# A change to a kernel

A Trainium2 kernel in raw Bass. Each change is traced through the code before it is run; then its result is given, and at the end why.

## The inputs

From the reference program:

~~~python
D_MODEL = 1024
BATCH = 1
SEQ = 512
DEPTH = 2
N_HEADS = 16
N_KV_HEADS = 2
HEAD_DIM = 64
GROUP = N_HEADS // N_KV_HEADS
ROT_DIM = HEAD_DIM // 4
ROPE_THETA = 500000.0
WINDOW = 128
BLOCK = 128
CONV_CH = D_MODEL // 2
CONV_WIDTH = 31
D_FF = -(-(8 * D_MODEL) // (3 * 256)) * 256
EPS = 1e-6
Q_W = N_HEADS * HEAD_DIM
KV_W = N_KV_HEADS * HEAD_DIM
IN_W = Q_W + 2 * KV_W + 2 * CONV_CH + 2 * D_MODEL
SPLITS = tuple(int(s) for s in np.cumsum([Q_W, KV_W, KV_W, CONV_CH, CONV_CH, D_MODEL])[:])
DEPTH_2 = 1
EXPAND = 2
D_MIX = EXPAND * D_MODEL
D_SSD = D_MIX // 2
D_SB = D_MIX - D_SSD
N_SSD_HEADS = D_SSD // HEAD_DIM
N_SB_HEADS = D_SB // HEAD_DIM
SSD_GROUPS = 2
SSD_STATE = 128
CONV_WIDTH_2 = 4
D_CONV = D_SSD + 2 * SSD_GROUPS * SSD_STATE
SSD_CHUNK = 128
SB_BLOCK = 128
D_FF_2 = -(-8 * D_MODEL // (3 * 256)) * 256
N_MOD = 6
IN_SPLITS = [int(s) for s in np.cumsum([D_SSD, D_CONV, N_SSD_HEADS, D_SB, D_SB])]
D_IN_PROJ = IN_SPLITS[-1] + D_SB
def setup_inputs(seed=0):
    out = dict(first_inputs(seed))
    for name, value in second_inputs(seed + 1).items():
        if name != "x":
            out[name + "_2"] = value
    return out
def setup_inputs(seed=0):
    import zlib
    import numpy as np
    out = dict(_drawn_inputs(seed))
    spreads = {}
    factors = {'norm_mix': 4.391,
     'q_norm': 8.0,
     'k_norm': 8.0,
     'sinks': 8.0,
     'conv_b': 2.93,
     'conv_ln_g': 5.027,
     'conv_ln_b': 5.571,
     'norm_ffn': 2.827,
     'b_ada_2': 5.878,
     'norm1_w_2': 8.0,
     'conv_b_2': 64.0,
     'd_skip_2': 200.0,
     'ssd_norm_w_2': 173.07,
     'q_norm_w_2': 80.627,
     'k_norm_w_2': 86.918,
     'norm2_w_2': 22.727}
    for name, (base, spread) in spreads.items():
        noise = np.random.default_rng([zlib.crc32(name.encode()), seed]).standard_normal(out[name].shape)
        drawn = base * np.exp(spread * noise) if base else spread * noise
        out[name] = __import__('jax').numpy.asarray(drawn.astype(out[name].dtype))
    for name, factor in factors.items():
        out[name] = (out[name] * factor).astype(out[name].dtype)
    return out
~~~

## The kernel

This version passes the check below. Parts that the changes do not touch are left out, as marked.

~~~python
import concourse.bass as bass
from concourse import mybir
from contextlib import ExitStack
F32, F32R, BF16, I32 = mybir.dt.float32, mybir.dt.float32r, mybir.dt.bfloat16, mybir.dt.int32
ACT, ALU = mybir.ActivationFunctionType, mybir.AluOpType
AX = mybir.AxisListType
P, T, D = 128, 512, 1024
KT = D // P
BLK = T // P
DEPTH = 2
HD, NH = 64, 16
FT = 22
# ... lines 13 to 15 left out
RW, RR = 4, 2
# ... lines 17 to 22 left out
    at, out = 0, {}
# ... lines 24 to 27 left out
LAYER_PARAMS, LAYER_COLS = columns([("norm_mix", KT), ("norm_ffn", KT), ("qk_gain", 9), ("sink", NH),
# ... lines 29 to 31 left out
                                ("conv_b", XT), ("dt_bias", 1), ("a_log", 1), ("d_skip", KT), ("ssd_norm", KT),
                                ("q_gain", 1), ("k_gain", 1)])
# ... lines 34 to 40 stand in the diff
            return on.enter_context(nc.sbuf_tensor(name, shape, dt))
        def stage(name):
            return ctx.enter_context(nc.semaphore(name))
        x = sb("x", [P, KT, T])
        with ExitStack() as region:
# ... lines 46 to 50 left out
        tmp = sb("tmp", [P, 6, T])
        par, cst = sb("par", [P, N_PARAMS]), sb("cst", [P, N_CONSTS])
# ... lines 53 to 59 stand in the diff
        small = sb("small", [P, 3])
        eps, q_gain, neg_a = small[:, 0:1], small[:, 1:2], small[:, 2:3]
        neg_sink = sb("neg_sink", [P, NH])
# ... lines 63 to 66 left out
        with ExitStack() as region:
# ... lines 68 to 86 left out
        with ExitStack() as region:
# ... lines 88 to 92 left out
            with ExitStack() as before_heads:
# ... lines 94 to 97 left out
                to_end, whole = sb("to_end", [P, BLK, NH], F32, before_heads), sb("whole", [P, BLK, NH], F32, before_heads)
            sb("under_v2", [P, BLK, D], F32, region)
            acs_t = sb("acs_t", [P, T], F32, region)
# ... lines 101 to 108 stand in the diff
            v2 = sb("v2", [P, BLK, D], F32, region)
            ls1 = sb("ls1", [P, 1280], F32, region)
        bank = ctx.enter_context(nc.psum_tensor("bank", [P, 8, T], F32))
# ... lines 112 to 126 left out
        sq_ready, sq_used = stage("sq_ready"), stage("sq_used")
        root_ready, rstd_ready = stage("root_ready"), stage("rstd_ready")
# ... lines 129 to 141 left out
        act_linked, dve_linked = stage("act_linked"), stage("dve_linked")
# ... lines 143 to 148 left out
        cb_ready, cb_out, bn_turned, bn_out = (stage(n) for n in ("cb_ready", "cb_out", "bn_turned", "bn_out"))
        xs_turned, xg_ready, xd_ready, state_ready, state_out = (stage(n) for n in ("xs_turned", "xg_ready", "xd_ready", "state_ready", "state_out"))
# ... lines 151 to 160 stand in the diff
        conv_summed, ln_summed = stage("conv_summed"), stage("ln_summed")
        rms_spread, scaled = stage("rms_spread"), stage("scaled")
# ... lines 163 to 166 left out
        ssd_added = stage("ssd_added")
        def par_l(l, name, j=0, n=1):
            at = l * LAYER_COLS + LAYER_PARAMS[name][0] + j
            return par[:, at:at + n]
        def par_m(name, j=0, n=1, rows=P):
            at = DEPTH * LAYER_COLS + MIX_PARAMS[name][0] + j
            return par[0:rows, at:at + n]
        def cst_of(name):
            at, n = CONSTS[name]
            return cst[:, at:at + n]
# ... lines 177 to 183 stand in the diff
        M_SWAP = [11, 14, 17, 19, 21, 23, 25, 27]
        EARLY_GATES = 3
        CO_FROM = 16 - EARLY_GATES
        ROOTS = 5
        KSUM, QSUM = 4, 16
        CB, MB, SB, RB = C_BLOCK2, DEPTH * M_LAYER, DEPTH * SQ_LAYER, ROOTS * DEPTH
        M_XBC, M_DT, M_Z, M_SQ, M_OUT = 0, 12, 13, 21, 37
        S_NORM1, S_SSD, S_HEADS, S_NORM2 = 0, 8, 16, 32
# ... lines 192 to 196 left out
        PAIRS = NH // 2
        def ssd_tile_after(t, i):
            n = SSD_FIRST * KT + SSD_STEP * t + i + 1
            return n // KT - 1 if n % KT == 0 else None
        v_tmp = [root, rstd]
# ... lines 202 to 207 stand in the diff
        @block.sync
        def _(sp):
            sp.dma_start(par[:, :], params).then_inc(params_in, 16)
            sp.dma_start(raw[:, 0, :], stream[0]).then_inc(raw_in[0], 16)
            first = CONSTS["keep"][0]
            sp.dma_start(cst[:, 0:first], consts[:, 0:first]).then_inc(consts_in, 16)
            sp.dma_start(raw[:, 1, :], stream[1]).then_inc(raw_in[1], 16)
            sp.dma_start(cst[:, first:], consts[:, first:]).then_inc(tables_in, 16)
            sp.dma_start(tmp[:, 4:6, :].rearrange("p a t -> p (a t)")[:, 0:5 * P], masks).then_inc(masks_in, 16)
            passes = (N_CHUNKS - RR) // RR
            with sp.Fori(0, passes) as i:
                for s in range(RR):
                    sp.wait_ge(lo_ready, i * RR + (s + 1))
                    sp.dma_start(raw[:, s, :], stream[bass.ds(i * RR + (s + RR), 1)].rearrange("a p n -> p (a n)")).then_inc(raw_in[s], 16)
            for c in range((passes + 1) * RR, N_CHUNKS):
                sp.wait_ge(lo_ready, c - RR + 1)
                sp.dma_start(raw[:, c % RR, :], stream[c]).then_inc(raw_in[c % RR], 16)
            for t in range(KT):
                sp.wait_ge(x_new, XN + 8 + t + 1)
                sp.dma_start(out_t[:, t, :], x[:, t, :]).then_inc(stored, 16)
            sp.wait_ge(stored, 16 * KT)
        @block.gpsimd
        def _(pool):
# ... lines 231 to 246 left out
            def tap(l, j):
# ... lines 248 to 255 left out
                if j == TAPS - 1:
                    pool.wait_ge(pool_linked, added)
                    nc.gpsimd.tensor_scalar(acc, acc, 0.5, par_l(l, "conv_b"), ALU.mult, ALU.add).then_inc(pool_conv, 1)
# ... lines 259 to 274 left out
        def _(act):
            links = [0]
            def link(instruction):
                links[0] += 1
                instruction.then_inc(act_linked, 1)
                act.wait_ge(act_linked, links[0])
# ... lines 281 to 291 left out
            def square(item, src):
                if item >= 2:
                    act.wait_ge(sq_used, item - 1)
                af(tmp[:, item % 2, :], src, ACT.Square).then_inc(sq_ready, 1)
            def root_of(item, dst, src, mean):
                act.wait_ge(sq_used, item)
                af(dst, src, ACT.Sqrt, bias=eps[0:src.shape[0], :], scale=mean).then_inc(root_ready, 1)
            def root_of_sum(n):
                act.wait_ge(sum_ready, n)
                if n <= N1:
                    af(root[:, :], bank[:, 4, :], ACT.Sqrt, bias=eps[:, :], scale=1.0 / D).then_inc(root_ready, 1)
                else:
                    af(rms[:, :], bank[:, 4, 0:BLK], ACT.Sqrt, bias=eps[:, :], scale=1.0 / D).then_inc(root_ready, 1)
            for j in range(4):
                act.dma_start(x[:, 2 * j:2 * j + 2, :], x_t[:, 2 * j:2 * j + 2, :]).then_inc(x_in[j], 16)
# ... lines 307 to 310 left out
            for l in range(DEPTH):
                c0, m0, s0 = l * C_LAYER, l * M_LAYER, l * SQ_LAYER
                for t in range(KT):
# ... lines 314 to 318 left out
                    af(hh[:, t, :], x[:, t, :], ACT.Copy, scale=par_l(l, "norm_mix", t)).then_inc(hh_ready, 1)
# ... lines 320 to 322 left out
                for t in range(CT):
                    round_chunk(c0 + C_U + 2 * t + RW)
                    act.wait_ge(lin_free, m0 + M_U + 2 * t + 1)
                    af(tmp[:, 2 + t % 2, :], tmp[:, 2 + t % 2, :], ACT.Tanh, scale=0.5).then_inc(half_tanh, 1)
# ... lines 327 to 339 left out
                act.wait_ge(sq_used, s0 + SQ_QK + 9)
                for n in range(BLK):
                    last = af(q_root[:, n * NH:n * NH + NH], bank[:, 4, QSUM + n * NH:QSUM + n * NH + NH], ACT.Sqrt, bias=q_floor[:, n:n + 1])
                last.then_inc(root_ready, 1)
                def gate(g):
# ... lines 345 to 347 left out
                    af(th[:, 1 - g // 8, g % 8, :], tmp[:, 2 + g % 2, :], ACT.Tanh, scale=0.5).then_inc(gate_tanh, 1)
# ... lines 349 to 351 left out
                def exps(g):
# ... lines 353 to 358 left out
                    for i in range(4):
                        kv, at = i // 2, n * NH + 2 * (2 * j + i % 2) + i // 2
                        af(prob[:, g % 2, i, lo:], bank[:, b + kv, (i % 2) * 2 * P + lo:(i % 2 + 1) * 2 * P], ACT.Exp,
                           bias=neg_max[:, g % 2, i:i + 1], scale=q_scale[:, at:at + 1], accum_out=den[:, g % 2, i:i + 1])
                    act.wait_ge(max_ready, 2 * (16 * l + g) + 2)
                    af(sink_exp[:, g % 2, :], sink_arg[:, g % 2, :], ACT.Exp).then_inc(exp_ready, 1)
                def merged_hi(m):
                    act.wait_ge(merged, KT * l + m + 1)
                    af(mh[:, m, :], tmp[:, 4 + m % 2, :], ACT.Copy, scale=0.5).then_inc(mh_ready, 1)
# ... lines 368 to 371 left out
                for g in range(16):
# ... lines 373 to 385 left out
                    if g == 9:
                        act.wait_ge(var_out, l + 1)
                        af(root[:, :], tmp[:, 5, :], ACT.Sqrt).then_inc(root_ready, 1)
                    if g == 11:
                        for t in range(CT):
                            act.wait_ge(conv_normed, CT * l + t + 1)
                            af(conv[:, t, :], conv[:, t, :], ACT.Silu, bias=par_l(l, "ln_b", t), scale=par_l(l, "ln_g", t)).then_inc(silu_ready, 1)
# ... lines 393 to 409 left out
                for t in range(KT):
# ... lines 411 to 414 left out
                    af(hh[:, t, :], x[:, t, :], ACT.Copy, scale=par_l(l, "norm_ffn", t)).then_inc(hh_ready, 1)
# ... lines 416 to 427 left out
                def load_ada(a):
                    if a >= 2:
                        act.wait_ge(ada_used, 24 * l + a - 1)
                    act.dma_start(ada_w[:, a % 2, :], ada[24 * l + a]).then_inc(ada_in[a % 2], 16)
# ... lines 432 to 438 left out
            def scaled_tiles(nu, shift):
                n = nu - N1
                def scale(t):
# ... lines 442 to 444 left out
                    af(tmp[:, 4 + t % 2, :], tmp[:, 2 + t % 2, :], ACT.Identity,
                       bias=mod[:, shift + t:shift + t + 1], scale=mod_gain[:, n, t:t + 1]).then_inc(scaled, 1)
# ... lines 447 to 460 left out
            for i in range(XT):
# ... lines 462 to 464 left out
                af(xc[:, i, :], xc[:, i, :], ACT.Silu, bias=par_m("conv_b", i)).then_inc(xc_ready, 1)
# ... lines 466 to 469 left out
            af(acs_t[:, :], acs_t[:, :], ACT.Ln, bias=1.0).then_inc(dt_log, 1)
# ... lines 471 to 484 left out
            def copy_v(t):
                act.wait_ge(used, CB + B_V + t + 1)
                if t >= 2:
                    act.wait_ge(v2_turned, t - 1)
                af(v_tmp[t % 2][:, :], bank[:, 6, :], ACT.Copy).then_inc(v2_copied, 1)
                round_chunk(CB + B_V + t + RW)
            def put_v(t):
                act.wait_ge(v2_turned, t + 1)
                af(v2[:, :, t * P:t * P + P], bank[:, 7, :].rearrange("p (a b) -> p a b", a=BLK), ACT.Copy).then_inc(v2_out, 1)
            for t in range(KT):
# ... lines 495 to 502 left out
                if t:
# ... lines 504 to 507 left out
                    square(SB + S_SSD + t - 1, z[:, t - 1, :])
            copy_v(KT - 1)
            act.wait_ge(y_out, KT)
            square(SB + S_SSD + KT - 1, z[:, KT - 1, :])
            put_v(KT - 1)
# ... lines 513 to 530 stand in the diff
            def heads_out(t):
                act.wait_ge(o_ready, t + 1)
                af(hh[:, t, :], bank[:, 7, :], ACT.Copy).then_inc(oh_ready, 1)
            for t in range(PAIRS):
                for e in range(2):
                    act.wait_ge(abs_ready, 2 * t + e + 1)
                    af(log1p[e], log1p[e], ACT.Exp, scale=-1.0).then_inc(log_exp, 1)
                for e in range(2):
                    act.wait_ge(log_exp, 2 * t + e + 1)
                    af(log1p[e], log1p[e], ACT.Ln, bias=1.0).then_inc(log1p_ready, 1)
# ... lines 541 to 573 left out
        def _(dve):
            links = [0]
            tt, ts, stt = nc.vector.tensor_tensor, nc.vector.tensor_scalar, nc.vector.scalar_tensor_tensor
            roots = [0]
            def link(instruction):
                links[0] += 1
                instruction.then_inc(dve_linked, 1)
                dve.wait_ge(dve_linked, links[0])
            def invert(dst, src):
                roots[0] += 1
                dve.wait_ge(root_ready, roots[0])
                nc.vector.reciprocal(dst, src).then_inc(rstd_ready, 1)
                dve.wait_ge(rstd_ready, roots[0])
            def add_square(item, t):
# ... lines 588 to 590 left out
                if t == 1:
                    tt(root[:, :], tmp[:, item % 2, :], tmp[:, 1 - item % 2, :], ALU.add).then_inc(sq_used, 2)
                else:
                    dve.wait_ge(sq_used, item + t)
                    tt(root[:, :], root[:, :], tmp[:, (item + t) % 2, :], ALU.add).then_inc(sq_used, 1)
            nc.vector.memset(eps[:, :], EPS).then_inc(eps_ready, 1)
            dve.wait_ge(params_in, 16)
            for l in range(DEPTH):
                c0, m0 = l * C_LAYER, l * M_LAYER
                def gained_rest(nu, t, gain):
                    dve.wait_ge(hh_ready, 8 * nu + t + 1)
                    stt(hl[:, t, :], x[:, t, :], gain, hh[:, t, :].bitcast(F32), ALU.mult, ALU.subtract).then_inc(hl_ready, 1)
# ... lines 603 to 606 left out
                def modulation():
                    dve.wait_ge(mod_sum, l + 1)
                    tt(mod[:, 24 * l:24 * l + 24], bank[:, 0, 0:24], par_m("b_ada", 24 * l, 24), ALU.add).then_inc(mod_ready, 1)
# ... lines 610 to 624 left out
                def taps(n):
                    for t, j in own[tapped[0]:tapped[0] + n]:
# ... lines 627 to 631 left out
                        if j == TAPS - 1:
                            ts(conv[:, t, :], acc, 0.5, par_l(l, "conv_b", t), ALU.mult, ALU.add).then_inc(conv_ready, 1)
                    tapped[0] += n
                for t in range(CT):
# ... lines 636 to 639 left out
                    tt(tmp[:, 2 + t % 2, :], bank[:, ma % 4, :], rstd[:, :], ALU.mult).then_inc(lin_free, 1)
# ... lines 641 to 646 left out
                    tt(tmp[:, 5, :], bank[:, (ma + 1) % 4, :], rstd[:, :], ALU.mult).then_inc(lin_free, 1)
                    dve.wait_ge(half_tanh, CT * l + t + 1)
                    dve.wait_ge(lin_free, m0 + ma + 2)
                    stt(glu[:, t, TAPS - 1:], tmp[:, 2 + t % 2, :], 1.0, tmp[:, 5, :], ALU.add, ALU.mult).then_inc(glu_ready, 1)
# ... lines 651 to 653 left out
                tt(k[:, :], bank[:, M_K % 4, :], rstd[:, :], ALU.mult).then_inc(lin_free, 1)
# ... lines 655 to 660 left out
                for t in range(KT):
# ... lines 662 to 664 left out
                    gain = par_l(l, "qk_gain", 1 + t)
                    stt(tmp[:, 4 + t % 2, :], bank[:, M_Q[t] % 4, :], gain, sin, ALU.mult, ALU.mult)
                    stt(q[:, t, :], bank[:, M_Q[t] % 4, :], gain, cos, ALU.mult, ALU.mult).then_inc(lin_free, 1)
                    if t:
                        turned_q(t - 1)
                    if t == 1:
                        invert(k_rstd[:, :], k_root[:, :])
                        nc.vector.tensor_copy(tmp[:, 2, :].rearrange("p (a b) -> p a b", b=HD), k_rstd[:, :].unsqueeze(2).to_broadcast([P, 2 * BLK, HD])).then_inc(k_wide, 1)
                        dve.wait_ge(k_spread, l + 1)
                        dve.wait_ge(lin_free, m0 + M_K + 1)
                        stt(k[:, :], k[:, :], par_l(l, "qk_gain", 0), bank[:, M_KSPREAD % 4, :], ALU.mult, ALU.mult).then_inc(lin_free, 1)
                    if t == 2:
# ... lines 677 to 679 left out
                        tt(k[:, :], k[:, :], tmp[:, 3, :], ALU.add).then_inc(k_ready, 1)
                    taps(TAPS_Q[t])
                dve.wait_ge(used, c0 + C_V + 1)
                tt(v_t[:, :], bank[:, M_V % 4, :], rstd[:, :], ALU.mult).then_inc(lin_free, 1)
                turned_q(KT - 1)
                taps(5)
                def gate(g, b):
# ... lines 687 to 689 left out
                    tt(tmp[:, 2 + g % 2, :], bank[:, b, :], rstd[:, :], ALU.mult).then_inc(gate_free, 1)
# ... lines 691 to 700 left out
                def maxima(g):
# ... lines 702 to 711 left out
                    tt(pairs_of(sink_arg[:, s, :]), of_heads(par_l(l, "sink", 0, NH)), pairs_of(neg_max[:, s, :]), ALU.add).then_inc(max_ready, 1)
# ... lines 713 to 806 left out
                for t in range(KT):
                    dve.wait_ge(used, c0 + C_WO + t + 1)
                    tt(x[:, t, :], x[:, t, :], bank[:, t % 4, :], ALU.add).then_inc(x_new, 1)
# ... lines 810 to 816 left out
                with dve.Fori(0, FT // 2) as i:
                    for p in range(2):
# ... lines 819 to 822 left out
                        tt(tmp[:, 2 + p, :], bank[:, b, :], rstd[:, :], ALU.mult).then_inc(lin_free, 1)
                        dve.wait_ge(used, i * 4 + (cg + 2 * p + 2))
                        tt(tmp[:, 4 + p, :], bank[:, b + 1, :] if b < 3 else bank[:, 0, :], rstd[:, :], ALU.mult).then_inc(lin_free, 1)
# ... lines 826 to 831 left out
                for a in range(24):
                    j, kk = a // KT, a % KT
                    dve.wait_ge(ada_in[a % 2], 16 * (12 * l + a // 2 + 1))
                    w, c_k, acc = ada_w[:, a % 2, :], cond[:, kk:kk + 1], ada_acc[:, j, :]
                    if kk:
                        stt(acc, w, c_k, acc, ALU.mult, ALU.add).then_inc(ada_used, 1)
# ... lines 838 to 840 left out
                for t in range(KT):
# ... lines 842 to 845 left out
                    tt(x[:, t, :], x[:, t, :], bank[:, t, :], ALU.add).then_inc(x_new, 1)
# ... lines 847 to 856 left out
            def scaled_tiles(nu, shift, half):
                n = nu - N1
                link(stt(mod_gain[:, n, :], mod[:, shift + 8:shift + 16], 1.0, par_m(half, 0, KT), ALU.add, ALU.mult))
                ts(q_gain[:, :], par_m("q_gain"), HD ** -0.5, None, ALU.mult).then_inc(mod_ready, 1)
# ... lines 861 to 888 left out
            ts(dt_t[:, :], bank[:, (MB + M_DT) % 4, :], par_m("dt_bias"), None, ALU.add).then_inc(lin_free, 1)
# ... lines 890 to 899 left out
            nc.vector.tensor_copy(dt_acs[:, :, :, :].rearrange("p a b c -> p (a b c)"), bank[:, 4, 0:2 * BLK * NH]).then_inc(dt_acs_ready, 1)
# ... lines 901 to 903 left out
            tt(to_end[:, :, :].rearrange("p a b -> p (a b)"), bank[:, 5, 0:BLK * NH], acs_n.rearrange("p a b -> p (a b)"), ALU.subtract).then_inc(end_diff, 1)
            for g in range(2):
                dve.wait_ge(cb_ready, g + 1)
                tt(cb[:, g, :].rearrange("p (a b) -> p a b", a=BLK), bank[:, 6, :].rearrange("p (a b) -> p a b", a=BLK) if g == 0 else bank[:, 7, :].rearrange("p (a b) -> p a b", a=BLK),
                                 keep.unsqueeze(1).to_broadcast([P, BLK, P]), ALU.mult).then_inc(cb_out, 1)
            for u in range(8):
                b, hf = u // 2, u % 2
                dve.wait_ge(xs_turned, u + 1)
                tt(xg[:, b, hf * T:hf * T + T].rearrange("p (a b) -> p a b", b=HD),
                                   bank[:, 4 + u % 4, :].rearrange("p (a b) -> p a b", b=HD),
                                   dt_n[:, b, 8 * hf:8 * hf + 8].unsqueeze(2).to_broadcast([P, 8, HD]), ALU.mult).then_inc(xg_ready, 1)
# ... lines 915 to 918 left out
            for b in range(3):
# ... lines 920 to 926 left out
                else:
                    dve.wait_ge(state_out, b)
                    link(tt(heads_of(carried[:, b, :]), heads_of(carried[:, b - 1, :]), per_head(whole[:, b, :]), ALU.mult))
                    tt(carried[:, b, :], carried[:, b, :], st, ALU.add).then_inc(state_out, 1)
            blocks_of = lambda ap: ap.rearrange("p (a b) -> p a b", a=BLK)
            def run_differences(t):
# ... lines 933 to 935 left out
                for e in range(2):
                    h, dst = 2 * t + e, within[t % 2][e]
                    link(tt(blocks_of(dst), blocks_of(bank[:, e, :]), acs_n[:, :, h].unsqueeze(2).to_broadcast([P, BLK, P]), ALU.subtract))
                    ts(dst, dst, 0.0, None, ALU.min).then_inc(run_diff, 1)
# ... lines 940 to 959 left out
            dve.wait_ge(v2_turned, KT)
            invert(rstd[:, :], root[:, :])
            invert(tmp[:, 2, :], root[:, :])
            for t in range(KT):
                stt(z[:, t, :], z[:, t, :], par_m("ssd_norm", t), rstd[:, :] if t < 4 else tmp[:, 2, :], ALU.mult, ALU.mult).then_inc(y_normed, 1)
            for t in range(KT):
                dve.wait_ge(ssdh_ready, t + 1)
# ... lines 967 to 991 stand in the diff
                ts(log1p[e].bitcast(I32), logit[e].bitcast(I32), 0x7FFFFFFF, None, ALU.bitwise_and).then_inc(abs_ready, 1)
            def softplus(t, e):
# ... lines 994 to 996 left out
                stt(soft[e], logit[e], 0.0, log1p[e], ALU.max, ALU.add).then_inc(soft_ready, 1)
                dve.wait_ge(soft_ready, 2 * t + e + 1)
                s1, s2, s3 = (soft[e][:, SB_AT[j]:SB_AT[j] + T - j * P] for j in (1, 2, 3))
                link(tt(later_soft[e][:, 2 * P:3 * P], s2[:, P:2 * P], s3, ALU.add))
                tt(later_soft[e][:, 0:P], s1[:, P:2 * P], s2[:, 0:P], ALU.add)
                tt(later_soft[e][:, P:2 * P], s1[:, 2 * P:3 * P], later_soft[e][:, 2 * P:3 * P], ALU.add).then_inc(suffix_ready, 1)
            def heads_out(t):
                dve.wait_ge(oh_ready, t + 1)
                tt(hl[:, t, :], bank[:, 7, :], hh[:, t, :].bitcast(F32), ALU.subtract).then_inc(ol_ready, 1)
# ... lines 1006 to 1012 stand in the diff
                add_ssd_after(t, 1)
# ... lines 1014 to 1020 left out
            for t in range(KT):
                dve.wait_ge(used, CB + B_WO + KT + t + 1)
                stt(x[:, t, :], bank[:, (MB + M_OUT + t) % 4, :], mod[:, 16 + t:17 + t], x[:, t, :], ALU.mult, ALU.add).then_inc(x_new, 1)
# ... lines 1024 to 1036 left out
            for t in range(KT):
# ... lines 1038 to 1041 left out
                stt(x[:, t, :], bank[:, t, :], mod[:, 40 + t:41 + t], x[:, t, :], ALU.mult, ALU.add).then_inc(x_new, 1)
        @block.tensor
        def _(pe):
            mm = nc.tensor.matmul
            def three(dst, slot, blk, xh, xl, start, stop):
                w = slice(blk * P, blk * P + P)
                mm(dst, wh[:, slot, w], xh, start=start, stop=False)
                mm(dst, wh[:, slot, w], xl, start=False, stop=False)
                return mm(dst, wl[:, slot, w], xh, start=False, stop=stop)
# ... lines 1051 to 1056 left out
            def sum_squares(item, dst, weights, start, stop):
                pe.wait_ge(sq_ready, item + 1)
                mm(dst, weights, tmp[:, item % 2, :], start=start, stop=stop).then_inc(sq_used, 1)
            def sum_of_squares(last_item):
                pe.wait_ge(sq_used, last_item + 1)
                mm(bank[:, 4, :], ones, root[:, :], start=True, stop=True).then_inc(sum_ready, 1)
            def sum_both_ways(last_item):
                pe.wait_ge(sq_used, last_item + 1)
                mm(bank[:, 4, :], ones, root[:, :], start=True, stop=True)
                for b in range(BLK):
                    last = mm(bank[:, 5, b:b + 1], root[:, b * P:b * P + P], ones[:, 0:1], start=True, stop=True)
                last.then_inc(sum_ready, 1)
            def spread_rms(n):
# ... lines 1070 to 1076 stand in the diff
            def modulation(l):
                pe.wait_ge(x_new, 16 * l + 9)
                pe.wait_ge(ada_used, 24 * (l + 1))
                for f in range(24):
                    last = mm(bank[:, 0, f:f + 1], ada_acc[:, f // KT, (f % KT) * P:(f % KT) * P + P], ones[:, 0:1], start=True, stop=True)
                last.then_inc(mod_sum, 1)
            pe.wait_ge(consts_in, 16)
            for l in range(DEPTH):
                c0, m0, s0 = l * C_LAYER, l * M_LAYER, l * SQ_LAYER
                def lin(c, m, before=lambda kk: None):
# ... lines 1087 to 1093 left out
                def with_inputs(kk):
                    pe.wait_ge(hl_ready, 16 * l + kk + 1)
                def head_sums(i):
                    pe.wait_ge(sq_ready, s0 + SQ_QK + i + 1)
                    if i < 2:
                        pe.wait_ge(root_ready, ROOTS * l + 1 + i)
# ... lines 1100 to 1102 left out
                    last.then_inc(sq_used, 1)
                def swap_q(t):
                    pe.wait_ge(lin_free, m0 + max(M_SWAP[t] - 3, M_Q[t] + 1))
                    mm(bank[:, M_SWAP[t] % 4, :], swap, tmp[:, 4 + t % 2, :], start=True, stop=True).then_inc(q_swapped, 1)
# ... lines 1107 to 1119 left out
                for t in range(1, KT):
# ... lines 1121 to 1129 left out
                    if t == 2:
                        pe.wait_ge(lin_free, m0 + M_KSPREAD + 1)
                        mm(bank[:, M_KSWAP % 4, :], swap, k[:, :], start=True, stop=True).then_inc(k_swapped, 1)
# ... lines 1133 to 1165 left out
                def out(m, b):
# ... lines 1167 to 1172 left out
                    for kk in range(CT):
                        if m == 0:
                            pe.wait_ge(cl_ready, CT * l + kk + 1)
# ... lines 1176 to 1180 left out
                pe.wait_ge(root_ready, ROOTS * l + 3)
                for g in range(16):
                    n, j = group(g)
                    if g == 7:
                        pe.wait_ge(conv_summed, l + 1)
                        pe.wait_ge(gate_free, 16 * l + g + EARLY_GATES)
                        mm(bank[:, 6, :], ones, tmp[:, 5, :], start=True, stop=True).then_inc(mean_ready, 1)
                    if g == 9:
                        pe.wait_ge(sq_used, s0 + SQ_LN + CT)
                        pe.wait_ge(gate_free, 16 * l + g + EARLY_GATES)
                        mm(bank[:, 6, :], ones, tmp[:, LN_TMP[0], :], start=True, stop=True).then_inc(ln_summed, 1)
# ... lines 1192 to 1225 left out
                def with_merged(kk):
                    pe.wait_ge(ml_ready, KT * l + kk + 1)
# ... lines 1228 to 1234 left out
                for s in range(4):
                    pe.wait_ge(x_new, 16 * l + 4 + (M_GU + s) % 4 + 1)
                    tile(cg + s, (cg + s) % RW, (M_GU + s) % 4, hh, hl,
                         (lambda kk: pe.wait_ge(hl_ready, 16 * l + 8 + kk + 1)) if s == 0 else lambda kk: None)
# ... lines 1239 to 1244 left out
                pe.wait_ge(root_ready, ROOTS * l + 5)
# ... lines 1246 to 1265 left out
            pe.wait_ge(sq_used, SB + S_NORM1 + KT)
# ... lines 1267 to 1271 left out
            for i in range(XT + 1):
                lin(CB + B_XBC + i, MB + i, (lambda kk: pe.wait_ge(hl_ready, 8 * N1 + kk + 1)) if i == 0 else lambda kk: None)
# ... lines 1274 to 1289 left out
            for t in range(KT):
                if t == 1:
                    pe.wait_ge(dt_ready, 1)
                    pe.wait_ge(root_ready, RB + 1)
# ... lines 1294 to 1339 left out
            def turn_v(t):
                pe.wait_ge(v2_copied, t + 1)
                if t:
                    pe.wait_ge(v2_out, t)
                for b in range(BLK):
                    last = turn(bank[:, 7, b * P:b * P + P], v_tmp[t % 2][:, b * P:b * P + P], ident)
                last.then_inc(v2_turned, 1)
# ... lines 1347 to 1361 left out
            for t in range(KT):
# ... lines 1363 to 1373 left out
                for b in range(BLK):
                    at = slice(b * P, b * P + P)
                    for e, half in enumerate(halves_of):
                        mm(bank[half, 2 + t % 2, at], xg[:, b, t * P + e * HD:t * P + e * HD + HD], within[t % 2][e][:, at],
                           start=b == 0, stop=b == 0, skip_group_check=True)
                pe.wait_ge(across_ready, 2 * t + 2)
                for b in range(1, BLK):
                    at = slice(b * P, b * P + P)
                    for e, half in enumerate(halves_of):
                        last = mm(bank[half, 2 + t % 2, at], carried[:, b - 1, t * P + e * HD:t * P + e * HD + HD], across[e][:, at],
                                  start=False, stop=True, skip_group_check=True)
                last.then_inc(y_ready, 1)
                if t:
# ... lines 1387 to 1404 stand in the diff
                    pe.wait_ge(run_exp, NH)
                    pe.wait_ge(lin_free, MB + M_SQ)
                else:
                    pe.wait_ge(lin_free, MB + M_SQ + i - 3)
                c = CB + B_Q + i
# ... lines 1410 to 1437 stand in the diff
                    pe.wait_ge(lin_free, MB + M_OUT)
                else:
                    pe.wait_ge(weight_ready, 2 * t)
                for j in (0, 1, 3, 2):
                    n = T - j * P
                    for e, half in enumerate(halves_of):
                        at = SB_BASE[e] + SB_AT[j]
                        mm(flat[:, at:at + n], k2[half, t, j * P:j * P + P], q2[half, t, j * P:T], start=j != 3, stop=False, skip_group_check=True)
                for e in range(2):
                    for j in (0, 1, 3, 2):
                        at = SB_BASE[e] + SB_AT[j]
                        last = mm(flat[:, at:at + P], ident_bf[:, :], diag_mask[:, :], start=False, stop=True, skip_group_check=True)
                    last.then_inc(logit_ready, 1)
# ... lines 1451 to 1458 stand in the diff
                    last = mm(flat[:, at:at + n], minus_later, src, start=False, stop=True, skip_group_check=True)
                    if j == 1:
                        pe.wait_ge(suffix_ready, h + 1)
                    if j < 3:
                        nxt = SB_AT[j + 1]
                        last = mm(flat[:, at + P:at + 2 * P], minus_ones, soft[e][:, nxt:nxt + P], start=False, stop=True, skip_group_check=True)
                    if j < 2:
                        last = mm(flat[:, at + 2 * P:at + n], minus_ones, later_soft[e][:, 0:2 * P] if j == 0 else later_soft[e][:, 2 * P:3 * P],
                                  start=False, stop=True, skip_group_check=True)
                last.then_inc(cum_ready, 1)
            def values(t):
                pe.wait_ge(weight_ready, 2 * t + 2)
# ... lines 1471 to 1477 stand in the diff
                        last = mm(bank[half, 7, j * P:T], v2[:, j, t * P + e * HD:t * P + e * HD + HD], soft[e][:, at:at + T - j * P],
                                  start=j == 0, stop=j == 3)
                last.then_inc(o_ready, 1)
            for t in range(PAIRS):
                n = SSD_FIRST * KT + SSD_STEP * t
                logits(t)
                ssd_block(n)
                ssd_block(n + 1)
# ... lines 1486 to 1494 left out
            for t in range(KT):
                if t < 4:
                    pe.wait_ge(weight_ready, NH)
# ... lines 1498 to 1500 left out
                tile(c, c % RW, (MB + M_OUT + t) % 4, hh, hl, (lambda kk: pe.wait_ge(ol_ready, kk + 1)) if t == 0 else lambda kk: None)
            pe.wait_ge(sq_used, SB + S_NORM2 + KT)
# ... lines 1503 to 1505 left out
            for s in range(4):
                pe.wait_ge(ffn_act, pg + s // 2 - 1)
                tile(cg + s, (cg + s) % RW, s, hh, hl, (lambda kk: pe.wait_ge(hl_ready, 8 * N2 + kk + 1)) if s == 0 else lambda kk: None)
            with pe.Fori(1, FT // 2) as i:
# ... lines 1510 to 1516 stand in the diff
            pe.wait_ge(al_ready, pg + FT)
            with pe.Fori(0, (FT - 2) // RW) as i:
# ... lines 1519 to 1521 left out
def arrange(inputs):
    import numpy as np
    f = {name: np.asarray(a) for name, a in inputs.items()}
    heads = np.arange(NH * HD).reshape(NH, HD)
# ... lines 1526 to 1530 left out
        return np.stack([a, b], axis=1).reshape(-1, P, D)
# ... lines 1532 to 1536 left out
        at = np.cumsum([0, NH * HD, P, P, CT * P, CT * P, D, D])
# ... lines 1538 to 1549 left out
    at = np.cumsum([0, D, XT * P, NH, D, D, D])
# ... lines 1551 to 1560 left out
    stream = np.concatenate(chunks)
    par = np.concatenate(cols, axis=1)
    i = np.arange(P)
    cst = np.zeros((P, N_CONSTS), np.float32)
# ... lines 1565 to 1582 left out
    cs, sn = np.ones((P, T), np.float32), np.zeros((P, T), np.float32)
    for h in range(2):
        cs[64 * h:64 * h + 8], cs[64 * h + 8:64 * h + 16] = np.cos(ang), np.cos(ang)
        sn[64 * h:64 * h + 8], sn[64 * h + 8:64 * h + 16] = -np.sin(ang), np.sin(ang)
    put("cos", cs)
    put("sin", sn)
    s = np.arange(2 * P)[None, :]
    rel = i[:, None] + P - s
    win = np.where((rel >= 0) & (rel < P), 0.0, NEG).astype(np.float32)
# ... lines 1592 to 1600 stand in the diff
    from concourse.bass_utils import run_bass_kernel_spmd
    nc = bacc.Bacc("TRN2", target_bir_lowering=False, num_devices=1)
    arrays, args = {}, []
    for name, a in arrange(inputs).items():
        a = np.ascontiguousarray(a)
        arrays[name] = a
        args.append(nc.dram_tensor(name, a.shape, mybir.dt.from_np(a.dtype), kind="ExternalInput").ap())
    args.append(nc.dram_tensor("out_t", (P, KT, T), F32, kind="ExternalOutput").ap())
    build(nc, *args)
# ... lines 1610 to 1612 left out
~~~

## The check

Each version is built for the chip and then run in the instruction-level simulator with its race detector on. The run must end, and the outputs must be finite and agree with the reference within bounds. A version can fail by a data race, a semaphore race, a deadlock, NaN or inf, wrong values, a read of memory that it has not written, or a refusal by the build. The simulator fills memory that was never written with NaN and refuses most reads of bytes that still belong to an earlier tile.

## Change 1, to the kernel above

~~~diff
--- before.py
+++ after.py
@@ -34,7 +34,7 @@
 N_PARAMS = LAYER_COLS * DEPTH + MIX_COLS
 CONSTS, N_CONSTS = columns([("ident", P), ("ones", P), ("halves", 64), ("later", P), ("keep", P), ("swap", P),
                             ("cos", T), ("sin", T)])
-def build(nc, x_t, stream, ada, params, consts, masks, spreads, out_t):
+def build(nc, x_t, stream, ada, params, consts, masks, out_t):
     ctx = ExitStack()
     with ctx:
         def sb(name, shape, dt=F32, on=ctx):
@@ -53,7 +53,6 @@
         win_mask, diag_mask = sb("win_mask", [P, 2 * 2 * P], BF16), sb("diag_mask", [P, P], BF16)
         ident_bf = sb("ident_bf", [P, P], BF16)
         rstd, root = sb("rstd", [P, T]), sb("root", [P, T])
-        rstd_q, rstd_k = root[0:NH, :], rstd[0:NH, :]
         cond = sb("cond", [P, KT])
         mod = sb("mod", [P, 48])
         mod_gain = sb("mod_gain", [P, 2, KT])
@@ -101,8 +100,6 @@
             dt_acs = sb("dt_acs", [P, 2, BLK, NH], F32, region)
         with ExitStack() as region:
             sh_ = sb("ssd_h", [P, KT, T], F32R, region)
-            with ExitStack() as early:
-                spread2 = sb("spread2", [NH, 8, P], F32, early)
             sp1 = sb("sp1", [P, 2048], F32, region)
             sl_ = sb("ssd_l", [P, KT, T], F32R, region)
             q2, k2 = sb("q2", [P, KT, T], F32, region), sb("k2", [P, KT, T], F32, region)
@@ -151,10 +148,9 @@
         run_ready, run_diff, run_exp, diff_exp = (stage(n) for n in ("run_ready", "run_diff", "run_exp", "diff_exp"))
         within_ready, across_ready, y_ready, y_out = (stage(n) for n in ("within_ready", "across_ready", "y_ready", "y_out"))
         y_normed, ssdh_ready, ssdl_ready = (stage(n) for n in ("y_normed", "ssdh_ready", "ssdl_ready"))
-        spread2_in, rb2_ready, qk2_normed, v2_turned, v2_out = (stage(n) for n in ("spread2_in", "rb2_ready", "qk2_normed", "v2_turned", "v2_out"))
+        blocks_ready, head_root, head_rstd, qk2_normed, v2_turned, v2_out = (stage(n) for n in ("blocks_ready", "head_root", "head_rstd", "qk2_normed", "v2_turned", "v2_out"))
         logit_ready, abs_ready, log_exp, log1p_ready, soft_ready, cum_ready, weight_ready, o_ready, oh_ready, ol_ready = (
             stage(n) for n in ("logit_ready", "abs_ready", "log_exp", "log1p_ready", "soft_ready", "cum_ready", "weight_ready", "o_ready", "oh_ready", "ol_ready"))
-        minus_ready = stage("minus_ready")
         pool_linked, pool_conv = stage("pool_linked"), stage("pool_conv")
         mean_out, var_out, gated = stage("mean_out"), stage("var_out"), stage("gated")
         co_ready, co_out = stage("co_ready"), stage("co_out")
@@ -177,7 +173,7 @@
         ident, ones, swap, halves = cst_of("ident"), cst_of("ones"), cst_of("swap"), cst_of("halves")
         cos, sin = cst_of("cos"), cst_of("sin")
         minus_later, keep = cst_of("later"), cst_of("keep")
-        minus_ones = swap
+        minus_ones, head_blocks = keep, swap
         SQ_MIX, SQ_QK, SQ_LN, SQ_FFN, SQ_LAYER = 0, 8, 17, 21, 29
         M_U, M_K, M_KSPREAD, M_KSWAP, M_V, M_VT, M_GU, M_LAYER = 0, 8, 12, 15, 26, 28, 29, 73
         M_Q = [9, 10, 13, 16, 18, 20, 22, 24]
@@ -202,6 +198,9 @@
         within = [[tmp[:, 2, :], tmp[:, 3, :]], [cos, sin]]
         across = [tmp[:, 4, :], tmp[:, 5, :]]
         SQUARES_AFTER = {0: [], 1: [], 2: [], 3: [0], 4: [1, 2], 5: [3, 4]}
+        ROOTS_AT = {0: [], 1: [], 9: [7, 8]} | {i: [i - 2] for i in range(2, 9)}
+        NORMS_AT = {0: [], 1: [], 2: [], 3: [0], 4: [1, 2], 9: [7, 8]} | {i: [i - 2] for i in range(5, 9)}
+        SSD_BANK = {1: 7}
         def group(g):
             return g % 4, g // 4
         block = ctx.enter_context(nc.Block())
@@ -513,18 +512,22 @@
             root_of(SB + S_SSD + 4, root[:, :], bank[:, 4, :], 1.0 / (D // 2))
             act.wait_ge(rstd_ready, RB + 2)
             root_of(SB + S_SSD + 8, root[:, :], bank[:, 5, :], 1.0 / (D // 2))
-            act.dma_start(spread2[:, :, :], spreads[0:NH, 0:8, :]).then_inc(spread2_in, 16)
             for t in range(KT):
                 act.wait_ge(y_normed, t + 1)
                 af(sh_[:, t, :], z[:, t, :], ACT.Copy).then_inc(ssdh_ready, 1)
+            def head_root_of(j):
+                act.wait_ge(sq_used, SB + S_HEADS + j + 1)
+                if j >= 2:
+                    act.wait_ge(qk2_normed, j - 1)
+                af(tmp[:, 2 + j % 2, :], bank[:, 4 + j % 2, :], ACT.Sqrt, bias=eps[:, :], scale=1.0 / HD).then_inc(head_root, 1)
             for i in range(16):
                 act.wait_ge(used, CB + B_Q + i + 1)
                 round_chunk(CB + B_Q + i + RW)
                 act.wait_ge(lin_free, MB + M_SQ + i + 1)
                 square(SB + S_HEADS + i, q2[:, i, :] if i < 8 else k2[:, i - 8, :])
-                if i == 8:
-                    root_of(SB + S_HEADS + 8, rstd_q, bank[0:NH, 6, :], 1.0 / HD)
-            root_of(SB + S_HEADS + 16, rstd_k, bank[0:NH, 7, :], 1.0 / HD)
+                for j in ROOTS_AT.get(i, [i - 1]):
+                    head_root_of(j)
+            head_root_of(15)
             for t in range(SSD_FIRST):
                 act.wait_ge(used, CB + B_WO + t + 1)
                 round_chunk(CB + B_WO + t + RW)
@@ -967,25 +970,26 @@
                 tt(sl_[:, t, :], z[:, t, :], sh_[:, t, :].bitcast(F32), ALU.subtract).then_inc(ssdl_ready, 1)
             def norm_head(i):
                 dst, gain = (q2[:, i, :], q_gain[:, :]) if i < 8 else (k2[:, i - 8, :], par_m("k_gain"))
-                dve.wait_ge(rb2_ready, i + 1)
-                stt(dst, dst, gain, bank[:, 4 + i % 2, :], ALU.mult, ALU.mult).then_inc(qk2_normed, 1)
+                dve.wait_ge(head_root, i + 1)
+                nc.vector.reciprocal(tmp[:, 2 + i % 2, :], tmp[:, 2 + i % 2, :]).then_inc(head_rstd, 1)
+                dve.wait_ge(head_rstd, i + 1)
+                stt(dst, dst, gain, tmp[:, 2 + i % 2, :], ALU.mult, ALU.mult).then_inc(qk2_normed, 1)
+            nc.vector.memset(minus_ones, -1.0)
+            link(nc.vector.memset(head_blocks, 0.0))
+            link(nc.vector.memset(head_blocks[0:HD, 0:HD], 1.0))
+            nc.vector.memset(head_blocks[HD:P, HD:P], 1.0).then_inc(blocks_ready, 1)
             dve.wait_ge(lin_free, MB + M_SQ)
             dve.wait_ge(ssdl_ready, KT)
             for i in range(16):
                 dve.wait_ge(used, CB + B_Q + i + 1)
                 nc.vector.tensor_copy(q2[:, i, :] if i < 8 else k2[:, i - 8, :], bank[:, (MB + M_SQ + i) % 4, :]).then_inc(lin_free, 1)
-                if i == 8:
-                    invert(rstd_q, rstd_q)
-                if i in (11, 12, 13, 14):
-                    norm_head(2 * (i - 11))
-                    norm_head(2 * (i - 11) + 1)
+                for j in NORMS_AT.get(i, [i - 1]):
+                    norm_head(j)
             def add_ssd(t):
                 dve.wait_ge(used, CB + B_WO + t + 1)
-                stt(x[:, t, :], bank[:, 6, :], mod[:, 16 + t:17 + t], x[:, t, :], ALU.mult, ALU.add).then_inc(ssd_added, 1)
-            invert(rstd_k, rstd_k)
+                stt(x[:, t, :], bank[:, SSD_BANK.get(t, 6), :], mod[:, 16 + t:17 + t], x[:, t, :], ALU.mult, ALU.add).then_inc(ssd_added, 1)
             add_ssd(0)
-            for i in range(8, 16):
-                norm_head(i)
+            norm_head(15)
             add_ssd(1)
             def absolute(t, e):
                 dve.wait_ge(logit_ready, 2 * t + e + 1)
@@ -1006,7 +1010,6 @@
             def add_ssd_after(t, i):
                 if ssd_tile_after(t, i) is not None:
                     add_ssd(ssd_tile_after(t, i))
-            nc.vector.memset(minus_ones, -1.0).then_inc(minus_ready, 1)
             for t in range(PAIRS):
                 absolute(t, 0)
                 absolute(t, 1)
@@ -1070,7 +1073,7 @@
                 for b in range(BLK):
                     last = mm(bank[:, 4, b:b + 1], root[:, b * P:b * P + P], ones[:, 0:1], start=True, stop=True)
                 last.then_inc(sum_ready, 1)
-                pe.wait_ge(rstd_ready, RB + 1 if n == 0 else RB + 6)
+                pe.wait_ge(rstd_ready, RB + 1 if n == 0 else RB + 4)
                 for b in range(BLK):
                     last = mm(bank[:, 5, b * P:b * P + P], rms[:, b:b + 1].to_broadcast([P, P]), ident, start=True, stop=True)
                 last.then_inc(rms_spread, 1)
@@ -1387,18 +1390,12 @@
                     sum_y(t - 1)
             sum_y(KT - 1)
             turn_v(KT - 1)
-            def spread_heads(i):
-                if i in (0, 8):
-                    pe.wait_ge(rstd_ready, RB + 4 + i // 8)
-                    pe.wait_ge(spread2_in, 16)
+            def head_squares(i):
+                if i == 0:
+                    pe.wait_ge(blocks_ready, 1)
                 if i >= 2:
-                    pe.wait_ge(qk2_normed, i - 1)
-                mm(bank[:, 4 + i % 2, :], spread2[:, i % 8, :], rstd_q if i < 8 else rstd_k, start=True, stop=True).then_inc(rb2_ready, 1)
-            def head_squares(i):
-                j = i % 8
-                if i == 8:
-                    pe.wait_ge(v2_out, KT)
-                sum_squares(SB + S_HEADS + i, bank[0:NH, 6 + i // 8, :], halves[:, 30 - 2 * j:46 - 2 * j], j == 0, j == 7)
+                    pe.wait_ge(head_root, i - 1)
+                sum_squares(SB + S_HEADS + i, bank[:, 4 + i % 2, :], head_blocks, True, True)
             for i in range(16):
                 if i < 4:
                     pe.wait_ge(y_out, KT)
@@ -1410,28 +1407,25 @@
                 tile(c, c % RW, (MB + M_SQ + i) % 4, hh, hl)
                 for j in SQUARES_AFTER.get(i, [i - 1]):
                     head_squares(j)
-                if i in (11, 12, 13, 14):
-                    spread_heads(2 * (i - 11))
-                    spread_heads(2 * (i - 11) + 1)
-            head_squares(15)
             def ssd_block(n):
                 t, kk = n // KT, n % KT
                 c = CB + B_WO + t
                 if kk == 0:
                     pe.wait_ge(lo_ready, c + 1)
-                    if t:
+                    if t >= 2:
                         pe.wait_ge(ssd_added, t)
                     else:
                         pe.wait_ge(ssdl_ready, KT)
-                        pe.wait_ge(qk2_normed, 8)
-                last = three(bank[:, 6, :], c % RW, kk, sh_[:, kk, :], sl_[:, kk, :], kk == 0, kk == KT - 1)
+                    if t == 1:
+                        pe.wait_ge(v2_out, KT)
+                last = three(bank[:, SSD_BANK.get(t, 6), :], c % RW, kk, sh_[:, kk, :], sl_[:, kk, :], kk == 0, kk == KT - 1)
                 if kk == KT - 1:
                     last.then_inc(used, 1)
-            for n in range(KT):
+            for n in range(2):
                 ssd_block(n)
-            for n in range(KT):
-                spread_heads(8 + n)
-                ssd_block(KT + n)
+            head_squares(15)
+            for n in range(2, 2 * KT):
+                ssd_block(n)
             def logits(t):
                 if t == 0:
                     pe.wait_ge(qk2_normed, 16)
@@ -1451,8 +1445,6 @@
             def later_sums(h):
                 e = h % 2
                 pe.wait_ge(soft_ready, h + 1)
-                if h == 0:
-                    pe.wait_ge(minus_ready, 1)
                 for j in (2, 3, 1, 0):
                     at, n = SB_BASE[e] + SB_AT[j], T - j * P
                     src = soft[e][:, SB_AT[j]:SB_AT[j] + n]
@@ -1471,7 +1463,7 @@
                 if t:
                     pe.wait_ge(ol_ready, t)
                 else:
-                    pe.wait_ge(v2_out, KT)
+                    pe.wait_ge(ssd_added, 2)
                 for j in range(BLK):
                     for e, half in enumerate(halves_of):
                         at = SB_AT[j]
@@ -1510,7 +1502,7 @@
                 for s in range(4):
                     pe.wait_ge(ffn_act, i * 2 + (pg + s // 2 - 1))
                     tile(i * 4 + (cg + s), (cg + s) % RW, s, hh, hl)
-            pe.wait_ge(root_ready, RB + 6)
+            pe.wait_ge(root_ready, RB + 4)
             pe.wait_ge(al_ready, pg + 1)
             cd = CB + B_DN
             down(cd, cd % RW, bass.ts(0, T), True, False, (ffn_act, pg + FT))
@@ -1592,9 +1584,7 @@
     masks = np.concatenate([win, win, np.where(i[:, None] >= i[None, :], NEG, 0.0)], axis=1).astype(np.float32)
     x_t = f["x"][0].T.reshape(KT, P, T).transpose(1, 0, 2)
     ada = f["w_ada_2"][0].reshape(KT, P, 6, D).transpose(2, 0, 1, 3).reshape(48, P, D)
-    row, tile_, at = np.arange(32)[:, None, None], np.arange(16)[None, :, None], i[None, None, :]
-    spreads = (row == 2 * tile_ + (at >= HD)).astype(np.float32)
-    return {"x_t": x_t, "stream": stream, "ada": ada, "params": par, "consts": cst, "masks": masks, "spreads": spreads}
+    return {"x_t": x_t, "stream": stream, "ada": ada, "params": par, "consts": cst, "masks": masks}
 def kernel(**inputs):
     import numpy as np
     import concourse.bacc as bacc
~~~

### Trace

1. Hunks in order. `build` and `arrange` lose `spreads`. `rstd_q`/`rstd_k` and `spread2` go. Semaphores `spread2_in`, `rb2_ready` and `minus_ready` go; `blocks_ready`, `head_root` and `head_rstd` come. `minus_ones` moves from `swap` to `keep`, and `head_blocks` takes `swap`. `ROOTS_AT`, `NORMS_AT` and `SSD_BANK` are new. ACT gets `head_root_of`, banks 4/5 into tmp 2/3. DVE's `norm_head` now inverts in tmp and is interleaved; memsets move earlier. `RB + 6` becomes `RB + 4` in two waits. PE's `head_squares` goes to banks 4/5 with full block weights. SSD tile 1 moves to bank 7, `head_squares(15)` follows two SSD blocks, and `values` waits on `ssd_added`.

2. Signature. `arrange` returns x_t, stream, ada, params, consts, masks; then `out_t` is appended. That matches `build(nc, x_t, stream, ada, params, consts, masks, out_t)`. The only printed use of `spreads` was the removed ACT DMA. Other uses would be in unprinted lines.

3. Layout. `spread2` (8*128 floats) was allocated and freed in `early` before `sp1` (2048 floats) took the same start, so `sp1` and everything after it keep their addresses.

4. Arithmetic. Is the new sum the right one? `head_blocks` is 1 on [0:64, 0:64] and on [64:128, 64:128], zero elsewhere. With lhsT as weights, output partition m gets the sum over its own 64-row half: one head, already spread. ACT takes sqrt(sum/HD + eps), DVE inverts, and `stt(dst, dst, gain, tmp...)` multiplies gain and reciprocal. This is the old value without the spreading matmul.

5. Weights. The zero memset is linked, then the first block is linked, and the last block increments `blocks_ready`. PE waits for 1 at i == 0. Start partition 64 is a quadrant start. The old `swap` readers are the layers' PE swaps, signalled by `q_swapped`/`k_swapped`; the DVE waits on them are in unprinted lines, but `swap` was already overwritten in the passing version.
   `keep` is read in print by DVE for `cb`, earlier in DVE's own queue. Whether another engine reads `keep` at the SSD stage is not printed; the cumulative-sum weights, if they are `keep`, precede `dt_acs_ready`.

6. `minus_ones` has no increment of its own. Could PE read it early? The memset precedes the linked memsets on VectorE, a strict FIFO by the Trainium skill's TensorE page. `later_sums` waits `soft_ready`, raised by a DVE instruction issued after several completion waits on later DVE work. The bytes are therefore set before the read.

7. Banks 4 and 5 at the start. Their last ACT reads are the two SSD roots. DVE's two inverts wait for both `root_ready` counts before the memsets are issued, so `blocks_ready` covers both banks. For i >= 2, PE waits `head_root >= i - 1`, meaning root i-2 has read the same bank.

8. tmp 2/3 at the start. `within[0]` is tmp 2/3, read by PE for even t. `tmp[:, 2, :]` is also read by DVE in the z normalisation for t >= 4. ACT has passed `y_normed` 8 before `head_root_of(0)`, and that root waits for a later PE matmul through `sq_used >= SB+17`. For j >= 2, `qk2_normed >= j - 1` means norm j-2 has finished with the slot.

9. First trips, for deadlock. PE tiles 0 to 3 need no new copy. After tile 3, squares 0 needs `sq_ready` from ACT i=0. ACT i=2: square 2 needs `sq_used` SB+17, which is squares 0, then root 0. PE tile 4, which needs copy 0, is followed by squares 1 (no root wait) and squares 2 (root 0, square 2). ACT i=3: square 3 needs squares 1, then root 1. DVE i=3: copy, norm 0.
   ACT i=4: `lin_free` from DVE's copy 4, square 4 after squares 2, root 2 after norm 0. DVE i=4: norm 1 after root 1, norm 2 after root 2; copy 4 was before both. PE i=5: squares 3 needs root 1; squares 4 needs square 4 and root 2, both from ACT i=4. Nothing circles.

10. Middle. ACT i=8 runs root 6, and norm 6 follows at DVE i=8. ACT i=9: square 9 first, then root 7 (squares 7 from PE i=8, norm 5), then root 8 (squares 8 from PE i=9, norm 6). Squares 8 needs `head_root >= 7`, root 6. DVE i=9 runs norms 7 and 8. PE i=10: squares 9 needs square 9, already issued, and root 7. ACT i=10: root 9 needs norm 7. Is tile 10's chunk available? It was rounded at ACT i=6.

11. Last. ACT i=15: square 15 needs squares 13; root 14 needs squares 14, after tile 15, and norm 12. PE then runs SSD blocks 0 and 1, whose chunk is rounded at ACT i=12 if `B_WO` is `B_Q + 16`; that constant is unprinted. Squares 15 needs root 13. Root 15 needs norm 13. DVE: norm 14, `add_ssd(0)` after SSD block 7, norm 15, `add_ssd(1)`. PE does not wait on DVE inside blocks 2 to 15, so both adds are reached.

12. In-place reads. Can norm write `q2` while ACT squares it? Root i needs squares i, which needs square i complete, so the write is behind it. The same chain passes through `lin_free` for the DVE copy, closing the same-engine read-after-write. The reciprocal is followed by a `head_rstd` wait before `stt` reads it.

13. Banks 6 and 7. SSD tile 0 enters bank 6 without the old `qk2_normed` wait. Its last reader is `copy_v(7)`; `turn_v(7)` on PE waited `v2_copied` 8. Tile 1 enters bank 7 after `v2_out` KT, the end of `put_v(7)`. Tile 2 waits `ssd_added` 2, so bank 6 is drained. `values(0)` writes bank 7 only after `ssd_added` 2, after `add_ssd(1)` read it; the v2 data is ordered through the earlier `v2_out` wait on the same queue.

14. Logits reach banks 0 to 5 from `SB_BASE`, which is unprinted. `logits(0)` waits `qk2_normed` 16, and norm 15 follows root 15, so banks 4 and 5 have been read, as have tmp 2 and 3.

15. Counts. `root_ready` and `rstd_ready` past RB were: norm1 1, SSD 2 and 3, heads 4 and 5, norm2 6. Without the heads, norm2 is 4. Both changed waits say `RB + 4`; DVE's `invert` counts by itself. `sq_used` still gains 16 for the heads, so `SB + S_NORM2` holds. Each new semaphore has one incrementing engine.

16. Weighing. No printed line gives a fault. The riskiest new access is SSD tile 1 in bank 7 beside `put_v` and `values(0)`, closed by `pe.wait_ge(v2_out, KT)` and `pe.wait_ge(ssd_added, 2)`. What stays open is an unprinted late reader of `keep`, or a stale name or count. The forecast is a pass.

Verdict before the run: it passes the check (chance of passing: 87 in 100).

### Result

The version passed the check.

## Why change 1 passed

A near version failed with a data race:

~~~text
RaceCondition: Single-core race (core 0)
WRITE(cst) without proper synchronization with prior op WRITE(cst) which is DVE instruction #1195, but this WRITE is only synchronized with DVE instructions through #1185.
Prior Instruction I-5222 : DVE Memset out=[dt.float32@cst_set+576:[[1728, 128], [1, 128]]] mode=Const constant=0 
Current Instruction I-5223 : DVE Memset out=[dt.float32@cst_set+576:[[1728, 64], [1, 64]]] mode=Const constant=1065353216  update:S[dve_linked]++1
~~~

From that version to this one:

~~~diff
--- before.py
+++ after.py
@@ -976,5 +976,5 @@
                 stt(dst, dst, gain, tmp[:, 2 + i % 2, :], ALU.mult, ALU.mult).then_inc(qk2_normed, 1)
             nc.vector.memset(minus_ones, -1.0)
-            nc.vector.memset(head_blocks, 0.0)
+            link(nc.vector.memset(head_blocks, 0.0))
             link(nc.vector.memset(head_blocks[0:HD, 0:HD], 1.0))
             nc.vector.memset(head_blocks[HD:P, HD:P], 1.0).then_inc(blocks_ready, 1)
~~~

The easiest place to break is the building of `head_blocks` from overlapping writes. The first memset puts 0.0 over all 128 by 128 of the old `swap` constant, and two more put 1.0 in its diagonal quarters. If a zero could land after a one, the head sums would be wrong.

`link(nc.vector.memset(head_blocks, 0.0))` raises `dve_linked` and makes the DVE wait for it before the next memset. The near version lacks only that `link`. Its message names the pair: I-5222 writes constant 0 over [128 by 128] of `cst` from element 576, and I-5223 writes 1065353216, the bits of 1.0, over [64 by 64] from the same element. Recounted from `CONSTS`, 128+128+64+128+128 = 576, which is `swap`. The prior write is DVE #1195, while synchronisation reached only #1185.

The rule comes from the message: program order on the DVE does not by itself order two overlapping writes for the checker. The Vector page states a like hazard for a same-engine read-after-write, not for this write-after-write; the chip was not run.

The third memset is disjoint from the second and follows both links. PE waits `blocks_ready` before reading. The root and norm ring in banks 4/5 and tmp 2/3 is held by `head_root` and `qk2_normed`, and bank 7 by `v2_out` and `ssd_added`.

The trace in hindsight. The forecast was right. No conclusion proved false. Step 11 is loose where it says that PE does not wait on DVE inside blocks 2 to 15: block 8 runs `pe.wait_ge(ssdl_ready, KT)`, a count that the DVE raises, but block 0 has already waited for the same value, so both adds are still reached. Step 5 decided it by recording that "The zero memset is linked", but it never asked what would happen between the overlapping memsets without that link; step 16 ranked bank 7 as the riskiest access instead. The counts in steps 7 to 15 recount correctly, such as `sq_used` SB+17 for root 0 and `RB + 4` for the last norm.

Steps 2, 5, 11 and 14 leaned on left-out lines: other uses of `spreads`, late readers of `keep` and the waits on the old `swap` readers, the value of `B_WO`, and `SB_BASE`. The pass settles these for the simulator only.

To carry over. When a change builds a constant on chip by overlapping writes on one engine, check each overlapping pair for a completion wait between them, as well as the semaphore that guards the first reader on another engine.
